# A change to a kernel

A Trainium2 kernel in Tile. Each change is traced through the code before it is run; then its result is given, and at the end why.

## The inputs

From the reference program:

~~~python
D_MODEL = 2048
BATCH = 1
SEQ = 512
DEPTH = 1
DEC_BATCH = 8
DEC_SEQ = 16
PAST_LEN = 512
CHUNK = 64
Q_BLOCK = 128
A_HEADS = 8
A_DK = 64
A_DV = 2 * A_DK
A_WIDTH = A_HEADS * A_DV
B_HEAD = 64
B_WIDTH = D_MODEL - A_WIDTH
B_HEADS = B_WIDTH // B_HEAD
W_RANK = 64
A_RANK = 64
G_RANK = 128
RW_COLS = 3 * B_WIDTH + W_RANK + A_RANK + G_RANK
RW_SPLITS = [B_WIDTH, 2 * B_WIDTH, 3 * B_WIDTH, 3 * B_WIDTH + W_RANK, 3 * B_WIDTH + W_RANK + A_RANK]
IN_COLS = 3 * A_WIDTH + RW_COLS
D_FF = 5632
FFN_CONV = 3
EPS = 1e-6
GN_EPS = 64e-5
kernel_name = 'hymba_diffattn_rwkv7_convffn_stream'
_first_inputs = setup_inputs
_narrow_inputs = setup_inputs
~~~

## The kernel

This version passes the check below. Parts that the changes do not touch are left out, as marked.

~~~python
import math
from contextlib import ExitStack
import concourse.bass as bass
import concourse.tile as tile
from concourse import mybir
from concourse._compat import with_exitstack
F32 = mybir.dt.float32
F16 = mybir.dt.float16
I32 = mybir.dt.int32
AF = mybir.ActivationFunctionType
ALU = mybir.AluOpType
AX = mybir.AxisListType
P = 128
D = 2048
KD = 16
TP = 512
NS = 8
TS = 16
T = TP + NS * TS
# ... lines 20 to 25 left out
HT = T // 2
# ... lines 27 to 38 left out
INV = 1.0 / (SW * SH)
# ... lines 40 to 70 left out
C_LM = 514
C_E16 = 516
NC = 532
C_ST = NC
C_DP = 0
C_DS = 64
C_SEL = 144
NST = 153
C_ID = NC + NST
def make_consts():
# ... lines 81 to 89 left out
    same = s[:, None] // 16 == t[None, :] // 16
# ... lines 91 to 96 left out
    st[:, C_DP:C_DP + 64] = (p % 64)[:, None] == np.arange(64)[None, :]
# ... lines 98 to 101 left out
    for g in range(2):
        stream = 4 * g + p // 32
        ok = stream[:, None] == (np.arange(P) // 16)[None, :]
        c[:, C_NEG + g * P:C_NEG + (g + 1) * P] = np.where(ok, 0.0, -1e30)
    c[:, C_LM] = p // 64
    c[:, C_LM + 1] = (p % 32) // 16
    c[:, C_E16:C_E16 + 16] = (p % 32)[:, None] == np.arange(16)[None, :]
    return c
class Interleave:
# ... lines 111 to 123 left out
    def start(self, banks):
        self.on = True
        self.free_at = {b: 0.0 for b in banks}
# ... lines 127 to 133 left out
    def op(self, e, cost):
# ... lines 135 to 140 left out
        q.append((s, s + cost))
# ... lines 142 to 145 left out
    def wait(self, us):
        if self.cur:
            self.cur.t = max(self.cur.t, self.clk) + us
    def spawn(self, gen, prio, t=None):
        if t is None:
            t = self.cur.t if self.cur else self.clk
        self.tasks.append(self.Task(gen, prio, t))
        self.tasks.sort(key=lambda z: z.prio)
    def take(self):
        b = min((b for b in self.free_at if b not in self.pinned), key=lambda b: self.free_at[b])
        self.pinned.add(b)
# ... lines 157 to 169 left out
    def resume(self, z):
# ... lines 171 to 183 left out
        try:
            z.want = z.gen.send(send) if w is not None or send is not None else next(z.gen)
# ... lines 186 to 210 left out
def layer_kernel(ctx: ExitStack, tc: tile.TileContext, xT, cT, vecs, consts, lamv, wada1, wada2,
# ... lines 212 to 215 left out
    def nm(s):
        uid[0] += 1
        return f"{s}_{uid[0]}"
    S = Interleave()
    MUL, ADD, SUB = ALU.mult, ALU.add, ALU.subtract
# ... lines 221 to 225 left out
    def mm(out, lhsT, rhs, start, stop):
        nc.tensor.matmul(out, lhsT, rhs, start=start, stop=stop, skip_group_check=True)
        n = free(out)
        if rhs.dtype == F16:
            S.pe(n / 2400 + 0.002)
        else:
            m = out.shape[0]
            S.pe(max(64, n) * 4 / 2400 / (4 if m <= 32 else 2 if m <= 64 else 1) + 0.005)
    def act(out, in_, func, scale=1.0, bias=0.0, accum=None):
        if accum is None:
            nc.scalar.activation(out, in_, func, scale=scale, bias=bias)
        else:
            nc.scalar.activation(out, in_, func, scale=scale, bias=bias, accum_out=accum)
        S.op("A", free(out) * 0.838e-3 + 0.09)
        if S.cur:
            S.cur.t += 0.13
# ... lines 242 to 244 left out
    def pt(out, a, b, op):
        nc.gpsimd.tensor_tensor(out, a, b, op)
        S.op("P", free(out) * 2.16e-3 + 0.13)
    def ts(out, a, s1, s2=None, op0=ALU.mult, op1=None):
        if op1 is None:
            nc.vector.tensor_scalar(out, a, s1, None, op0)
        else:
            nc.vector.tensor_scalar(out, a, s1, s2, op0, op1)
        S.op("V", free(out) * 0.55e-3 + 0.07)
    def stt(out, a, s, b, op0, op1):
        nc.vector.scalar_tensor_tensor(out, a, s, b, op0, op1)
        S.op("V", free(out) * 1.04e-3 + 0.07)
    def cpy(out, a, psum=False):
        nc.vector.tensor_copy(out, a)
        S.op("V", free(out) * (1.04e-3 if psum else 0.55e-3) + 0.07)
    def rec(out, a):
        nc.vector.reciprocal(out, a)
        S.op("V", free(out) * 6.5e-3 + 0.07)
    def rmax(out, a):
        nc.vector.reduce_max(out, a, axis=AX.X)
        S.op("V", free(a) * 1.04e-3 + 0.07)
# ... lines 266 to 271 left out
    cp = ctx.enter_context(tc.tile_pool(name="cp", bufs=1))
# ... lines 273 to 278 left out
    S.mk = bank
# ... lines 280 to 286 left out
    ident = cp.tile([P, P], F32, name="ident")
    ones = cp.tile([P, 1], F32, name="ones")
# ... lines 289 to 294 left out
    def split(hl, st, n, sw=SW):
        act(hl[:, 0, :n], st[:, :n], AF.Copy, scale=sw)
        stt(hl[:, 1, :n], st[:, :n], sw, hl[:, 0, :n], MUL, SUB)
# ... lines 298 to 300 left out
        pool, tag, bufs = wpools[uid[1] % len(wpools)]
# ... lines 302 to 304 left out
        pool, bufs = whpools[uid[2] % len(whpools)]
# ... lines 306 to 312 left out
    def gstep(ps, it, rhs, n0, n1, first, last):
# ... lines 314 to 318 left out
        mm(ps[:, :n], wh_, rl, False, False)
        mm(ps[:, :n], wl_, rh, False, last)
    def gemm(ps, order, rhs, n0, n1):
        for i, it in enumerate(order):
            gstep(ps, it, rhs, n0, n1, i == 0, i == len(order) - 1)
            S.pump()
    def rsqrt(out, src, pool, tag):
        shp = list(src.shape)
        y = pool.tile(shp, F32, tag=tag + "y", name=nm("rsy"))
        t = pool.tile(shp, F32, tag=tag + "t", name=nm("rst"))
        hx = pool.tile(shp, F32, tag=tag + "h", name=nm("rsh"))
        ts(t.bitcast(I32), src.bitcast(I32), 1, None, ALU.arith_shift_right)
        ts(y.bitcast(I32), t.bitcast(I32), -1, 0x5F3759DF, MUL, ADD)
        ts(hx, src, -0.5)
        for it in range(3):
            tt(t, y, y, MUL)
            tt(t, t, hx, MUL)
            stt(out if it == 2 else y, t, 1.5, y, ADD, MUL)
    def split_act(hl, src, n0, n1):
        act(hl[:, 0, n0:n1], src, AF.Copy)
        tt(hl[:, 1, n0:n1], src, hl[:, 0, n0:n1], SUB)
    def sv(ap2):
        return ap2.rearrange("p (s t) -> p s t", t=TS)
    def sb(v):
        return v.unsqueeze(2).broadcast_to([P, NS, TS])
    hT = ap_.tile([P, KD, 2, T], F16, tag="A", name="hT")
    def rh_h(k, part, n0, n1):
        return hT[:, k, part, n0:n1]
    START = (49, 48, 24, 32, 40)
    mix_pool = ctx.enter_context(ExitStack())
    mc = mix_pool.enter_context(tc.tile_pool(name="mc", bufs=1))
    cst = mc.tile([P, NC], F32, name="cst")
    vec = mc.tile([P, NV], F32, name="vec")
    cta = mc.tile([P, KD, 32], F32, name="cta")
    ssh = mc.tile([P, 26, NS], F32, name="ssh")
    sho = mc.tile([P, 26, 9], F32, name="sho")
    w0h = mc.tile([P, 8], F32, name="w0h")
    a0h = mc.tile([P, 8], F32, name="a0h")
    nkk_v = mc.tile([P, 8], F32, name="nkk_v")
    ka2 = mc.tile([P, 8], F32, name="ka2")
# ... lines 359 to 365 stand in the diff
        return lpa.tile([P, 1 + TP + NS * (TS + 1)], F32, tag="ext", bufs=3, name=nm("ext"))
    def ext_s(e):
        return e[:, 1 + TP:].rearrange("p (s t) -> p s t", t=TS + 1)
    def ext_mix(pool, e, idx, tag, x=None):
        es = ext_s(e)
        if x is None:
            x = pool.tile([P, T], F32, tag=tag, name=nm(tag))
        nc.gpsimd.memset(e[:, 0:1], 0.0)
        nc.gpsimd.tensor_copy(es[:, :, 0:1], ssh[:, idx, :].unsqueeze(2))
        nc.gpsimd.tensor_copy(sho[:, idx, 0:1], e[:, TP:TP + 1])
        nc.gpsimd.tensor_copy(sho[:, idx, 1:9].unsqueeze(2), es[:, :, TS:TS + 1])
        mu = vec[:, V_MU + idx:V_MU + idx + 1]
        if len(x.shape) == 2:
            xp, xsv, vp, vs = x[:, 0:TP], sv(x[:, TP:T]), lambda z: z, lambda z: z
        else:
            xp, xsv = x[:, 0:TP // 32], x[:, TP // 32:].rearrange("p b (u t) -> p b u t", t=TS)
            vp = lambda z: z.rearrange("p (b t) -> p b t", t=32)
            vs = lambda z: z.rearrange("p (b u) t -> p b u t", u=2)
        tt(xp, vp(e[:, 0:TP]), vp(e[:, 1:1 + TP]), SUB)
        tt(xsv, vs(es[:, :, 0:TS]), vs(es[:, :, 1:1 + TS]), SUB)
        stt(xp, xp, mu, vp(e[:, 1:1 + TP]), MUL, ADD)
        stt(xsv, xsv, mu, vs(es[:, :, 1:1 + TS]), MUL, ADD)
        return x
    first_ext = {}
    with ExitStack() as sx:
        sp = sx.enter_context(tc.tile_pool(name="sp", bufs=1))
        cin = sp.tile([P, KD, 9], F32, name="cin")
        cs0 = sp.tile([P, NST], F32, name="cs0")
        gsm = sp.tile([P, KD, 9], F32, name="gsm")
        shm = sp.tile([P, KD, 9], F32, name="shm")
        lam_in = sp.tile([P, 4, 64], F32, name="lam_in")
        xg = [sp.tile([P, XG, T], F32, name=f"x_{j}") for j in range(KD // XG)]
        xs = [xg[j // XG][:, j % XG, :] for j in range(KD)]
        nc.sync.dma_start(cin, cT)
        for j, z in enumerate(xg):
            nc.sync.dma_start(z, xT[:, XG * j:XG * j + XG, :])
        nc.scalar.dma_start(vec, vecs)
        nc.scalar.dma_start(ident, consts[:, C_ID:C_ID + P])
        nc.scalar.dma_start(cst, consts[:, 0:NC])
        nc.scalar.dma_start(cs0, consts[:, C_ST:C_ST + NST])
        nc.scalar.dma_start(lam_in, lamv)
        nc.scalar.dma_start(ssh, sshT)
        nc.vector.memset(ones, 1.0)
        nc.gpsimd.memset(cta, 0.0)
        cth = sp.tile([P, KD, 9], F32, name="cth")
        act(cth, cin, AF.Tanh, scale=0.5)
        ts(cth, cth, 0.5, 0.5, MUL, ADD)
# ... lines 413 to 420 left out
        for i in range(5):
            mm(stb[:, i:i + 1], acc[:, i * P:(i + 1) * P], ones[:, 0:1], True, True)
        ms = sp.tile([P, 5], F32, name="ms")
        rs = sp.tile([P, 5], F32, name="rs")
        ts(ms, stb[:, 0:5], 1.0 / D, EPS, MUL, ADD)
        rsqrt(rs, ms, sp, "rq")
        rb = sp.tile([P, T], F32, name="rb")
        for n0, n1 in HN:
            ps = bank(4 if n0 else 3)
            for i in range(n0 // P, n1 // P):
                mm(ps[:, i * P - n0:(i + 1) * P - n0], rs[:, i:i + 1].broadcast_to([P, P]), ident, True, True)
            cpy(rb[:, n0:n1], ps[:, :n1 - n0], psum=True)
        b1 = sp.tile([P, KD], F32, name="b1")
        g16 = sp.tile([P, KD], F32, name="g16")
        ts(b1, vec[:, V_BADA + 16:V_BADA + 32], 1.0, None, ADD)
        ts(g16, vec[:, V_GPM:V_GPM + KD], SH)
# ... lines 437 to 443 left out
        def modulation(j):
# ... lines 445 to 452 left out
            act(asb, ab, AF.Copy)
            mo = sB[:, P + 18 * j:P + 18 * j + 18]
            for q in range(2):
                mm(mo[:, 9 * q:9 * q + 9], asb[:, q * P:(q + 1) * P], cs0[:, C_SEL:C_SEL + 9], j == 0 and q == 0, True)
            ts(shm[:, j, :], mo[:, 0:9], vec[:, V_BADA + j:V_BADA + j + 1], SH, ADD, MUL)
            ts(gsm[:, j, :], mo[:, 9:18], b1[:, j:j + 1], g16[:, j:j + 1], ADD, MUL)
        def modulated(j):
# ... lines 460 to 462 left out
            act(hf[:, 0:TP], xn[:, 0:TP], AF.Identity, scale=gsm[:, j, 0:1], bias=shm[:, j, 0:1])
# ... lines 464 to 469 left out
                for i, ci in enumerate(cis):
                    nc.sync.dma_start(st[:, 512 * i:512 * i + 512], winT[ci, :, u * 512:u * 512 + 512])
                hl = whtile() if n == 1024 else sp.tile([P, 2, 512], F16, tag="wq", bufs=2, name=nm("wq"))
                split(hl, st, n)
                for i, ci in enumerate(cis):
                    units0[u, ci] = (hl, 4 * i)
        units_of(0)
        modulation(0)
        modulation(1)
        modulated(0)
        for j in range(KD):
            if j + 2 < KD:
                modulation(j + 2)
            if j + 1 < KD:
                modulated(j + 1)
            if j % 4 == 0 and j < 12:
                units_of(j // 4 + 1)
            for n, ci in enumerate(START):
                hl, kk = units0[j // 4, ci]
                kk += j % 4
                wh_, wl_ = hl[:, 0, kk * P:(kk + 1) * P], hl[:, 1, kk * P:(kk + 1) * P]
                for r in range(2):
                    o = pbank[ci][:, 0:TP] if r == 0 else sbank[ci]
                    n0, n1 = (0, TP) if r == 0 else (TP, T)
                    first = j == 0 and (r == 0 or n == 0)
                    mm(o, wh_, rh_h(j, 0, n0, n1), first, False)
                    mm(o, wh_, rh_h(j, 1, n0, n1), False, False)
                    mm(o, wl_, rh_h(j, 0, n0, n1), False, j == KD - 1)
        ts(w0h, vec[:, V_W0:V_W0 + 8], 0.5)
        ts(a0h, vec[:, V_A0:V_A0 + 8], 0.5)
        ts(nkk_v, vec[:, V_KK:V_KK + 8], -1.0)
        ts(ka2, vec[:, V_KA:V_KA + 8], 0.5)
        ts(kb2, ka2, -1.0, 1.0, MUL, ADD)
        ts(gsub, vec[:, V_GSUB:V_GSUB + 1], (1.0 - LAM_INIT) * SH)
        lpr = sp.tile([P, 2, 64], F32, name="lpr")
        lsm = sp.tile([P, 2], F32, name="lsm")
        tt(lpr, lam_in[:, 0:4:2, :], lam_in[:, 1:4:2, :], MUL)
        nc.vector.reduce_sum(lsm, lpr, axis=AX.X)
        act(lsm, lsm, AF.Exp)
        stt(lam, lsm[:, 0:1], LAM_INIT, lsm[:, 1:2], ADD, SUB)
# ... lines 510 to 518 stand in the diff
        def parts_of(hl, x):
            act(hl[:, 0], x, AF.Copy, scale=SH)
            stt(hl[:, 1], x, SH, hl[:, 0], MUL, SUB)
        for ci in START:
            e = ext_tile()
            act(e[:, 1:1 + TP], pbank[ci][:, 0:TP], AF.Copy, scale=INV)
            act(ext_s(e)[:, :, 1:TS + 1], sv(sbank[ci]), AF.Copy, scale=INV)
            first_ext[ci] = e
            if ci == 49:
                x = ext_mix(sp, e, ci - 24, "x49")
                act(x, x, AF.Tanh, scale=0.5)
                ts(x, x, 0.5, 0.5, MUL, ADD)
                parts_of(sg, x)
            elif ci == 48:
                x = ext_mix(sp, e, ci - 24, "x48")
                act(x[0:64, :], x[0:64, :], AF.Tanh)
                hl = sp.tile([P, 2, T], F16, name="twhl")
                parts_of(hl, x)
                for u in range(2):
                    for z in range(2):
                        o = 64 * (u ^ z)
                        nc.gpsimd.dma_start(tw[o:o + 64, z], hl[64 * z:64 * z + 64, u])
    whpools[:] = [(wp, WH)]
    lp = mix_pool.enter_context(tc.tile_pool(name="lp", bufs=1, reuse_waits="tile"))
    man = ctx.enter_context(ExitStack())
    man.enter_context(tc.manual_schedule(engines={mybir.EngineType.PE}))
    S.start([2, 3, 4, 5, 6, 7])
    gb = Rot([0, 1])
    fl = set()
    def in_chunk(ci, evac):
        us = [unit(winT[ci, :, u * 1024:(u + 1) * 1024], 1024) for u in range(2)]
        order = [(us[k // 8], k % 8, k) for k in range(KD)]
        for h, (n0, n1) in enumerate(HN):
            ps = gb()
            gemm(ps, order, rh_h, n0, n1)
            evac(h, n0, n1, ps)
    def rw_in(ci):
        e = ext_tile()
        def ev(h, n0, n1, ps):
            if h == 0:
                act(e[:, 1:385], ps[:, 0:384], AF.Copy, scale=INV)
            else:
                act(e[:, 385:513], ps[:, 0:128], AF.Copy, scale=INV)
                act(ext_s(e)[:, :, 1:TS + 1], sv(ps[:, 128:256]), AF.Copy, scale=INV)
        in_chunk(ci, ev)
        return e
    HS = (slice(0, 64), slice(64, 128))
# ... lines 566 to 572 left out
    zer = lp.tile([P, T], F32, tag="pts", name="zer")
# ... lines 574 to 581 left out
        for (n0, n1), ps in zip(HN, pst):
            fn(ps[:, :n1 - n0], n0, n1)
    mt_, direct = [], set()
    def mixed(k, n0, n1, src, tile_):
        if mt_:
            direct.add((k, n0))
# ... lines 588 to 597 left out
    def rwkv(c, er, ek, ev):
        if c:
            yield lambda: ("rest", c - 1, 1) in fl
# ... lines 601 to 606 left out
        fl.add(("ext", c))
        if c > 1:
            yield lambda: ("out", c - 2) in fl
# ... lines 610 to 618 left out
        S.wait(3.0 if c else W0[1])
        wl = lp.tile([P, 3, P], F16, tag="lora", name=nm("lora"))
        wg = lp.tile([P, 2, P], F16, tag="lorg", bufs=2, name=nm("lorg"))
        act(wl[:, 0:2], lw[:, 0:2], AF.Copy, scale=SW)
        for z in range(2):
            stt(wl[HS[z], 2], lw[HS[z], z], SW, wl[HS[z], z], MUL, SUB)
        act(wg[:, 0], lw[:, 2], AF.Copy, scale=SW)
        stt(wg[:, 1], lw[:, 2], SW, wg[:, 0], MUL, SUB)
        def lora_mm(ps, z, n0, n1):
            mm(ps, wl[:, z], tw[:, z, n0:n1], True, False)
            mm(ps, wl[HS[z], 2], tw[HS[z], z, n0:n1], False, True)
        pst = yield 2
        on_halves(pst, lambda ps, n0, n1: lora_mm(ps, 0, n0, n1))
        on_halves(pst, lambda ps, n0, n1: act(L1[:, n0:n1], ps, AF.Tanh, scale=0.5 * INV, bias=w0h[:, c:c + 1]))
        pst = yield 2
        on_halves(pst, lambda ps, n0, n1: lora_mm(ps, 1, n0, n1))
        on_halves(pst, lambda ps, n0, n1: act(th[:, n0 // 32:n1 // 32], v32(ps), AF.Tanh, scale=0.5 * INV, bias=a0h[:, c:c + 1]))
        ts(L1, L1, 1.0, None, ADD)
        yield 0
        cur, nxt = L1, L0
        for s in (1, 2, 4, 8):
            tt(v16(nxt)[:, :, s:], v16(cur)[:, :, s:], v16(cur)[:, :, :16 - s], ADD)
            cpy(v16(nxt)[:, :, :s], v16(cur)[:, :, :s])
# ... lines 642 to 646 left out
        act(Dc, L1, AF.Exp, scale=-0.5 * C_DEC)
        act(Rc, L1, AF.Exp, scale=0.5 * C_DEC)
        cpy(dcol[:, 0:16], Dc[:, 31:TP:32])
        cpy(dcol[:, 16:24], Dc[:, TP + 15:T:16])
        ts(v32(nk), xk, nkk_v[:, c:c + 1])
# ... lines 652 to 654 left out
        heads = cst[:, C_BONE:C_BONE + P:64]
# ... lines 656 to 658 left out
        ts(nrm, ssp[:, 0:10].rearrange("p (i h) -> p i h", h=2), 1e-24, None, ALU.max)
        for h in range(2):
            for q in range(4):
                rec(wrow[HB[h], q:20:4], nrm[QH[q], :, h])
        act(v32(t2), th, AF.Identity, scale=ka2[:, c:c + 1], bias=kb2[:, c:c + 1])
        tt(xk, xk, v32(t2), MUL)
        yield 0
        ts(th, th, 0.5, 0.5, MUL, ADD)
        stt(th, v32(nk), -1.0, th, MUL, MUL)
        yield 0
        stt(v32(t2), v32(xr), vec[:, V_RK + c:V_RK + c + 1], xk, MUL, MUL)
        def bonus():
            pst = yield 2
            on_halves(pst, lambda ps, n0, n1: mm(ps, cst[:, C_BONE:C_BONE + P], t2[:, n0:n1], True, True))
            on_halves(pst, lambda ps, n0, n1: tt(bo[:, n0:n1], xv[:, n0:n1], ps, MUL))
            fl.add(("bonus", c))
        S.spawn(bonus(), 1)
        S.spawn(chain(c, wg, dcol, bo), 0)
        for s in range(2):
            n3 = 2 * c + s - 3
            if n3 >= 0:
                yield lambda: ("cs", n3 // 2, n3 % 2) in fl
# ... lines 681 to 685 left out
            cpy(AR[:, 0:npb, 0:1], v32(nk[:, q0:q1])[:, :, 0:1])
            tt(AR[:, 0:npb, 1:32], v32(nk[:, q0:q1])[:, :, 1:32], v32(Dc[:, q0:q1])[:, :, 0:31], MUL)
            if s:
# ... lines 689 to 691 left out
                cpy(ARs[:, :, :, 0:1], nks[:, :, :, 0:1])
# ... lines 693 to 698 left out
            for i in range(NB):
                for h in range(2):
                    mm(pst[i // 5][HS[h], (i % 5) * 64:(i % 5) * 64 + 64], BT[HS[h], i, :], AR[HS[h], i, :], True, True)
            for i in range(NB):
                m = C_MP if i < npb else C_MS
                stt(GB[:, i, 0:64], pst[i // 5][:, (i % 5) * 64:(i % 5) * 64 + 64], wrow[:, NB * s + i:NB * s + i + 1],
                    cst[:, m:m + 64], MUL, MUL)
# ... lines 706 to 708 left out
            S.spawn(inverse(c, s, gd), 0)
# ... lines 710 to 718 left out
            for i in range(NB):
                for h in range(2):
                    mm(pst[i // 5][HS[h], (i % 5) * 64:(i % 5) * 64 + 64], BT[HS[h], i, :], ident[HS[h], HS[h]], True, True)
# ... lines 722 to 726 left out
            for i in range(NB):
                for h in range(2):
                    t0 = 32 * (NB * s + i)
                    mm(pst[i // 5][HK[h], (i % 5) * 64:(i % 5) * 64 + 64], xv[HS[h], t0:t0 + 32],
                       ident[HS[h], HS[h]], True, True)
            for u in range(2):
                for h in range(2):
                    act(VT[HK[h], 5 * u:5 * u + 5, :], pst[u][HK[h], 0:320].rearrange("p (b k) -> p b k", k=64), AF.Copy)
            if s:
                yield lambda: ("bonus", c) in fl
            fl.add(("rest", c, s))
            yield 0
    def inverse(c, s, gd):
        GB, VT = segs[c, s].GB, segs[c, s].VT
        td = tds[(2 * c + s) % 3]
        S.wait(IW[0])
        yield 0
        if c or s:
            yield lambda: ("inv", 2 * c + s - 1) in fl
# ... lines 746 to 754 left out
        S.wait(IW[1])
        yield 0
        for k in range(15):
# ... lines 758 to 760 left out
            pt(tv, X[:, k:k + 1, 0:m].broadcast_to([4 * NB, n, m]),
               AU[:, k, k + 1:16].unsqueeze(2).broadcast_to([4 * NB, n, m]), MUL)
            pt(X[:, k + 1:16, 0:m], X[:, k + 1:16, 0:m], tv, ADD)
            if k % YI == YI - 1:
                yield 0
        cpy(TU[:, 1], X.rearrange("p t j -> p j t"))
# ... lines 767 to 770 left out
        fl.add(("inv", 2 * c + s))
        S.wait(IW[2])
# ... lines 773 to 775 left out
        S.wait(IW[3])
# ... lines 777 to 782 left out
        for h in range(2):
            stt(UT[HB[h]], ps[HB[h], 0:160].rearrange("p (b j) -> p b j", j=16), cst[HB[h], C_LM + 1:C_LM + 2],
                cst[HB[h], C_E16:C_E16 + 16].unsqueeze(1).broadcast_to([32, NB, 16]), MUL, ADD)
# ... lines 786 to 789 left out
        for h in range(2):
            cpy(VT[HB[h], :, 0:16], ps[HB[h], 0:160].rearrange("p (b j) -> p b j", j=16), psum=True)
        yield lambda: ("rest", c, s) in fl
# ... lines 793 to 797 left out
        for u in range(2):
            for h in range(2):
                act(GB[HB[h], 5 * u:5 * u + 5, 32:128], pst[u][HB[h], 0:480].rearrange("p (b k) -> p b k", k=96), AF.Copy)
        fl.add(("seg", c, s))
    def first(sg_, i, pc, rhs_s, rhs_v, start):
        for h in range(2):
            mm(pc[HS[h]], sg_.AR[HS[h], i, :], rhs_s(h), start, False)
        for h in range(2):
            mm(pc[HB[h]], sg_.GB[HK[h], i, 0:32], rhs_v(h), False, True)
    def streams(c, dcol):
        sn = lp.tile([P, NS, 64], F32, tag="sn", name=nm("sn"))
        nc.sync.dma_start(sn, wkv0[c])
        yield lambda: ("seg", c, 1) in fl and ("yt", c) in fl
# ... lines 811 to 813 left out
        msk = cst[:, C_SM:C_SM + 2]
# ... lines 815 to 818 left out
        for q in range(4):
            first(sg_, 6 + q, pc[:, q], lambda h: sn[HS[h], 2 * q:2 * q + 2, :], lambda h: vrep[HK[h], q], q == 0)
# ... lines 821 to 823 left out
        S.wait(1.0)
        yield 0
        for q in range(4):
            for h in range(2):
                mm(p2[HS[h], q], GB[HS[h], 6 + q, 64:128], XV[HS[h], q], q == 0, True)
# ... lines 829 to 831 left out
        for q in range(4):
            for h in range(2):
                mm(pc[HK[h], q], GB[HS[h], 6 + q, 32:64], XV[HS[h], q], False, True)
        tm = lp.tile([P, 4, 64], F32, tag="ytm", name=nm("ytm"))
        ts(tm, pc[:, :, 1], msk[:, 1:2])
        for h in range(2):
            stt(ytk[QH[2 + h], 6:10, :], pc[HK[h], :, 0], msk[HK[h], 0:1], tm[HK[h]], MUL, ADD)
# ... lines 839 to 841 left out
        fl.add(("streams", c))
    def chain(c, wg, dcol, bo):
        if c:
            yield lambda: ("chain", c - 1) in fl and ("streams", c - 1) in fl
        S.spawn(streams(c, dcol), 1)
        St = lp.tile([P, 64], F32, tag="S", bufs=3, name=nm("S"))
        nc.gpsimd.memset(St, 0.0)
        yield lambda: ("seg", c, 0) in fl
        for b in range(16):
            s, i = divmod(b, NB)
            if i == 0 and s:
                fl.add(("cs", c, 0))
                yield lambda: ("seg", c, 1) in fl
# ... lines 855 to 862 left out
            first(sg_, i, pc, lambda h: St[HS[h], :], lambda h: VT[HK[h], i, :], b % 8 == 0)
            t0 = S.cur.t
            cpy(VT[HB[0], i, :], pc[HB[0]], psum=True)
            t1, S.cur.t = S.cur.t, t0
            act(VT[HB[1], i, :], pc[HB[1]], AF.Copy)
            S.cur.t = max(t1, S.cur.t)
            p2, = yield 1
            for h in range(2):
                mm(p2[HS[h], 0:64], GB[HS[h], i, 64:128], VT[HS[h], i, :], True, True)
            S2 = lp.tile([P, 64], F32, tag="S", bufs=3, name=nm("S"))
            stt(S2, St, dcol[:, b:b + 1], p2[:, 0:64], MUL, ADD)
            t_chain = S.cur.t
            for h in range(2):
                mm(pc[HK[h]], GB[HS[h], i, 32:64], VT[HS[h], i, :], False, True)
            S.cur.t = t_chain
            St = S2
            if b % 8 == 7:
                if b == 7:
                    if c:
                        yield lambda: ("gn", c - 1) in fl
                    ytks[c] = ytk = lp.tile([P, 10, 64], F32, tag="ytk", name=nm("ytk"))
                    fl.add(("yt", c))
# ... lines 885 to 889 left out
                for b0, b1, q, o in parts:
                    for h in range(2):
                        act(ytk[QH[q + h], o:o + b1 - b0, :], yb[HK[h], b0:b1, :], AF.Copy)
# ... lines 893 to 895 left out
        fl.add(("chain", c))
        yield lambda: ("streams", c) in fl
        fl.add(("cs", c, 1))
        if c:
            yield lambda: ("out", c - 1) in fl
# ... lines 901 to 905 left out
        ts(vs, vs, -1.0 / 64)
# ... lines 907 to 910 left out
        ts(vs, vs, 1.0 / 64, GN_EPS, MUL, ADD)
# ... lines 912 to 919 left out
        fl.add(("gn", c))
        act(ys, ys, AF.Identity, scale=vec[:, V_LNW + c:V_LNW + c + 1], bias=vec[:, V_LNB + c:V_LNB + c + 1])
# ... lines 922 to 928 left out
        on_halves(pst, lambda ps, n0, n1: stt(ys[:, n0:n1], ys[:, n0:n1], SH * INV, ps, MUL, MUL))
        yield 0
        mixed(8 + c, 0, T, ys, lambda: lp.tile([P, T], F32, tag="t3", name=nm("hl")).bitcast(F16))
        fl.add(("out", c))
# ... lines 933 to 935 left out
    def softmax(s_ps, n, pt, D_out, dmask, extra):
        mx = lp.tile([P, 2], F32, tag="mx", bufs=3, name=nm("mx"))
        sm = lp.tile([P, 2], F32, tag="sm", bufs=3, name=nm("sm"))
        rmax(mx[:, 0:1], s_ps)
        if extra is not None:
            rmax(mx[:, 1:2], extra)
            tt(mx[:, 0:1], mx[:, 0:1], mx[:, 1:2], ALU.max)
        ts(mx[:, 0:1], mx[:, 0:1], -0.125)
        act(pt[:, 0:n], s_ps, AF.Exp, scale=0.125, bias=mx[:, 0:1], accum=sm[:, 0:1])
        if extra is not None:
            act(pt[:, n:n + P], extra, AF.Exp, scale=0.125, bias=mx[:, 0:1], accum=sm[:, 1:2])
            tt(sm[:, 0:1], sm[:, 0:1], sm[:, 1:2], ADD)
        rec(sm[:, 0:1], sm[:, 0:1])
        ts(D_out, dmask, sm[:, 0:1])
        S.wait(1.1)
    def sub_norm(osb, n, tag):
        ssq = lp.tile([P, n], F32, tag="ssq" + tag, name=nm("ssq"))
        rr = lp.tile([P, n], F32, tag="rr" + tag, name=nm("rr"))
        for i in range(n):
            jk = lp.tile([P, P], F32, tag="jk", name=nm("jk"))
            act(jk, osb[:, i, :], AF.Square, accum=ssq[:, i:i + 1])
        ts(ssq, ssq, 1.0 / P, EPS, MUL, ADD)
        rsqrt(rr, ssq, lp, "aq" + tag)
        dgs = []
        for i in range(n):
            dg = lp.tile([P, P], F32, tag="dga" + tag, bufs=2, name=nm("dga"))
            ts(dg, ident, rr[:, i:i + 1])
            dgs.append(dg)
        S.wait(0.7)
# ... lines 965 to 968 left out
    def ring_fill(n):
        if n < len(ring_src):
# ... lines 971 to 973 left out
            ring.append((z, max(S.clk, S.cur.t if S.cur else 0.0) + 4.0))
    for n in range(RING):
        ring_fill(n)
    def attn_streams(h, qb, kT, vtk):
        osb = lp.tile([P, 2, P], F32, tag="osbs", name=nm("osbs"))
        for g in range(2):
            n0 = 16 * h + 8 * g
            spi, = yield ("pin", 1)
            sps = bank(spi)
            for i in range(4):
                while S.cur.t < ring[n0 + i][1]:
                    S.cur.t = ring[n0 + i][1]
                    yield 0
                mm(sps[32 * i:32 * i + 32, :], qb[:, 4 * g + i, :], ring[n0 + i][0], True, True)
                ring_fill(n0 + i + RING)
            sp2, = yield 1
            for i in range(4):
                mm(sp2[32 * i:32 * i + 32, 0:P], qb[:, 4 * g + i, :], kT[:, TP:T], True, True)
            nw = lp.tile([P, P], F32, tag="nw", name=nm("nw"))
            tt(nw, sp2[:, 0:P], cst[:, C_NEG + g * P:C_NEG + (g + 1) * P], ADD)
            pt = lp.tile([P, T], F32, tag="pts", name=nm("pts"))
            Dm = lp.tile([P, 80], F32, tag="Dms", name=nm("Dms"))
            softmax(sps, 512, pt, Dm, dsl, nw)
            S.unpin(spi)
            aps, = yield 1
            for k in range(5):
                mm(aps[:, k * 80:k * 80 + 80], pt[:, k * P:(k + 1) * P], Dm, True, True)
            aT = lp.tile([P, 5, 80], F32, tag="aTs", name=nm("aTs"))
            act(aT, aps[:, 0:400].rearrange("p (k q) -> p k q", q=80), AF.Copy)
            opi, = yield ("pin", 1)
            ops = bank(opi)
            for k in range(4):
                while S.cur.t < ring[n0 + 4 + k][1]:
                    S.cur.t = ring[n0 + 4 + k][1]
                    yield 0
                cvt = ring[n0 + 4 + k][0].rearrange("p (i d) -> p i d", d=P)
                for i in range(4):
                    mm(ops[32 * i:32 * i + 32, 0:P], aT[:, k, 16 * i:16 * i + 32], cvt[:, i, :], k == 0, False)
                ring_fill(n0 + 4 + k + RING)
            for i in range(4):
                mm(ops[32 * i:32 * i + 32, 0:P], aT[:, 4, 16 * i:16 * i + 32], vtk[:, 4, :], False, True)
            act(osb[:, g, :], ops[:, 0:P], AF.Copy)
            S.unpin(opi)
        dgs = sub_norm(osb, 2, "s")
        tp, = yield 1
        for i in range(2):
            mm(tp[:, i * P:(i + 1) * P], osb[:, i, :], dgs[i], True, True)
        om = lp.tile([P, NS * TS], F32, tag="oms", name=nm("oms"))
# ... lines 1022 to 1056 stand in the diff
            tp, = yield 1
            for i in range(2):
                mm(tp[:, i * P:(i + 1) * P], osb[:, i0 + i, :], dgs[i], True, True)
            act(om[:, i0 * P:(i0 + 2) * P], tp[:, 0:256], AF.Copy, scale=gsub[:, 0:1])
        mixed(h, 0, TP, om[:, 0:TP], lambda: lp.tile([P, TP], F32, tag="ptp0", name=nm("hlp")).bitcast(F16))
        fl.add(("ap", h))
    attended = lambda h: ("as", h) in fl and ("ap", h) in fl
    ALT = 6
    def attention(h, qb, qT, kT, vT):
        if h:
            yield lambda: attended(h - 1)
        vtk = lp.tile([P, 5, P], F32, tag="vtk", name=nm("vtk"))
        for i0, i1 in ((0, 4), (4, 5)):
            ps, = yield 1
            for i in range(i0, i1):
# ... lines 1072 to 1079 stand in the diff
    def attn_in(h):
        qb = qbd[h == ALT]
        if h == ALT:
            vT, kT, qT = (ext_tile()[:, 0:n] for n in (T, T, TP))
        else:
            qT = lp.tile([P, TP], F32, tag="qT", name=nm("qT"))
            kT = lp.tile([P, T], F32, tag="kT", name=nm("kT"))
            vT = lp.tile([P, T], F32, tag="vT", name=nm("vT"))
        def ev_q(hf, n0, n1, ps):
            if hf == 0:
                act(qT[:, 0:384], ps[:, 0:384], AF.Copy, scale=INV)
            else:
                act(qT[:, 384:512], ps[:, 0:128], AF.Copy, scale=INV)
                for m in range(2):
                    act(qb[HS[m], :, 16 * m:16 * m + 16], sv(ps[HS[m], 128:256]), AF.Copy, scale=INV)
        def ev_to(dst):
            def f(hf, n0, n1, ps):
                act(dst[:, n0:n1], ps[:, :n1 - n0], AF.Copy, scale=INV)
            return f
        in_chunk(16 + h, ev_to(vT))
        in_chunk(8 + h, ev_to(kT))
        in_chunk(h, ev_q)
        nc.gpsimd.dma_start(kTo[h], kT)
        nc.gpsimd.dma_start(vTo[h], vT)
        S.spawn(attention(h, qb, qT, kT, vT), 2)
    comps = [(0, ggm, V_GPO, "gt"), (1, shf, 0, "sh"), (2, gsf, V_GPF, "sc"), (3, ggf, V_GPOF, "gt")]
    def ada():
        S.wait(W0[0])
        yield 0
        for i, out, g_off, kind in comps:
            acc = lp.tile([P, 512], F32, tag="acc", name=nm("acc"))
            for k in range(KD):
                ws = []
                for u in range(2):
                    w = lp.tile([P, 1024], F32, tag="wa", bufs=2, name=nm("wa"))
                    nc.sync.dma_start(w, wada2[i, k, u])
                    ws.append(w)
                S.wait(6.0)
                ab, = yield 1
                for u in range(2):
# ... lines 1120 to 1122 left out
                if k == 0:
                    cpy(acc, ab, psum=True)
                else:
                    tt(acc, acc, ab, ADD)
                S.wait(3.0)
                yield 0
            tp, = yield 1
            for s in range(4):
                mm(tp[:, s * P:(s + 1) * P], acc[:, s * P:(s + 1) * P], ident, True, True)
# ... lines 1132 to 1134 left out
            if kind == "sh":
                ts(out, out, SH)
                continue
            if kind == "sc":
                ts(out, out, 1.0, SH, ADD, MUL)
            tt(out, out, vec[:, g_off:g_off + KD].unsqueeze(2).broadcast_to([P, KD, 9]), MUL)
        fl.add("ada")
    S.spawn(ada(), 3)
    S.spawn(rwkv(0, first_ext[24], first_ext[32], first_ext[40]), 0)
    nr, na = 1, 0
    while nr < 8 or na < 8:
        can_r = nr < 8 and ("ext", nr - 1) in fl
        can_a = na < min(8, nr) and (
            na == 0 or (("ext", 7) in fl if na == ALT else attended(na - 1 - (na == ALT + 1))))
        if can_r and (nr <= na + 1 or nr == na + 2 and not can_a):
            es3 = [rw_in(24 + nr), rw_in(32 + nr), rw_in(40 + nr)]
            S.spawn(rwkv(nr, *es3), 0)
# ... lines 1152 to 1159 left out
    mt_.append(mt)
    there = [k for k in range(KD) if ("out", k - 8) in fl or ("as", k) in fl and ("ap", k) in fl]
# ... lines 1162 to 1168 left out
    for n0, n1 in HF:
        for k in there:
            nc.sync.dma_start(mt[:, k, :, n0:n1], mxd[k][:, :, n0:n1])
    in_dram = {k: [z for z, f in (((0, TP), "ap"), ((TP, T), "as")) if (f, k) in fl] for k in KORD[NT:] if k < 8}
    for k, z in in_dram.items():
        for n0, n1 in z:
# ... lines 1175 to 1177 left out
    for hf in range(2):
        for j in range(NE):
            pi = None if hf == 0 and j < 2 else S.take()
            early[j, hf] = (orders[j], gb() if pi is None else bank(pi), pi)
# ... lines 1182 to 1197 left out
    class SumSq:
        def __init__(self, pool, tags=(("qa", 4), ("sq", 2), ("rbt", 2)), n=HT):
            self.pool, self.acc, self.tags, self.ps, self.n, self.nb = pool, None, tags, None, n, n // 64
        def tile(self, i):
            tag, bufs = self.tags[i]
            return self.pool.tile([P, self.n], F32, tag=tag, bufs=bufs, name=nm("sq"))
        def add(self, src):
            first = self.acc is None
            sq = self.tile(0 if first else 1)
            act(sq, src, AF.Square)
            if first:
                self.acc = sq
            else:
                nc.gpsimd.tensor_tensor(self.acc, self.acc, sq, ADD)
        def sum(self, ps, more=()):
            self.ps = ps
            z = [self.acc, *more]
            for n, sq in enumerate(z):
                for i in range(self.nb):
                    mm(ps[0:64, i:i + 1], sq[:, 64 * i:64 * i + 64], ones[:, 0:1], n == i == 0, n == len(z) - 1)
        def rstd(self, ps=None):
            if self.ps is None:
# ... lines 1220 to 1222 left out
            ts(ms, self.ps[0:64, 0:self.nb], 1.0 / D, EPS, MUL, ADD)
            rsqrt(rs, ms, self.pool, "nq")
            return rs
        def rows(self, ps, rs):
            for i in range(self.nb):
                mm(ps[:, 64 * i:64 * i + 64], rs[:, i:i + 1].broadcast_to([64, P]), ident[0:64, 0:64], True, True)
            rb = self.tile(2)
            act(rb, ps[:, :self.n], AF.Copy)
            return rb
    def gate_add(out, src, res, gg, n0, n1):
        p1 = min(n1, TP) - n0
        stt(out[:, 0:p1], src[:, 0:p1], gg[:, 0:1], res[:, 0:p1], MUL, ADD)
# ... lines 1235 to 1237 left out
    def split_neg(hi, lo, src):
        act(hi, src, AF.Copy, scale=-1.0)
        stt(lo, src, -1.0, hi, MUL, SUB)
    def form(i, k, src, pool=False):
        if i in (2, 5):
            split_neg(FB[:, i, k, 0], FB[:, i, k, 1], src)
        elif pool:
            act(FB[:, i, k, 0], src, AF.Copy)
            pt(FB[:, i, k, 1], src, FB[:, i, k, 0], SUB)
        else:
            split_act(FB[:, i, k], src, 0, HT)
    def post_mix(hf, sums):
        n0, n1 = HF[hf]
        xts = []
        def xload(j):
            xts.append(op.tile([P, HT], F32, tag="xt", bufs=8, name=nm("xt")))
# ... lines 1254 to 1256 left out
        S.wait(2.0)
# ... lines 1258 to 1264 left out
        for j in range(KD):
# ... lines 1266 to 1273 left out
            sums.add(m)
# ... lines 1275 to 1277 left out
        S.wait(0.0 if hf else 2.0)
# ... lines 1279 to 1284 left out
        if hf:
            def on(i, k):
                return pt if k in PQ[i] else tt
            def h2(i, k, m, j):
                on(i, k)(m, m, rb, MUL)
                act(m, m, AF.Identity, scale=gsf[:, j, 0:1], bias=shf[:, j, 0:1])
            for k in range(8):
# ... lines 1292 to 1296 left out
                else:
                    stt(b12, b12, gsf[:, k, 0:1], rb, MUL, MUL)
                    stt(b11, b12, c12, b11, ADD, SUB)
# ... lines 1300 to 1308 left out
            fl.add(("h2", 1))
            for k in range(8):
# ... lines 1311 to 1313 left out
                else:
                    stt(b12, b22, shf[:, k, 0:1], b12, SUB, SUB)
# ... lines 1316 to 1324 left out
            for k in range(8):
                b21, b22 = mo[:, 8 + k, HF[0][0]:HF[0][1]], parts(k)[2]
                pt(b21, b21, b22, SUB)
# ... lines 1328 to 1331 left out
        for j in range(KD):
# ... lines 1333 to 1336 left out
            act(m[:, 0:p1], m[:, 0:p1], AF.Identity, scale=gsf[:, j, 0:1], bias=shf[:, j, 0:1])
# ... lines 1338 to 1343 left out
        S.cur.t = max(S.eng["A"], S.eng["V"])
        yield 0
        fl.add(("h2", 0))
# ... lines 1347 to 1350 left out
    def out_done(j, hf, ps):
        n0, n1 = HF[hf]
        act(mo[:, j, n0:n1], ps[:, :HT], AF.Copy, scale=INV)
        sums[hf].add(mo[:, j, n0:n1])
    for hf, (n0, n1) in enumerate(HF):
        for j in range(NE):
# ... lines 1357 to 1361 left out
            if pi is not None:
                S.free_at[pi] = S.eng["A"]
                S.pinned.discard(pi)
    for hf, (n0, n1) in enumerate(HF):
# ... lines 1366 to 1373 left out
        S.spawn(post_mix(hf, sums[hf]), 1, S.eng["A"])
    def product(ps, hl, i, first, last):
        for k in range(8):
            gstep(ps, (hl, k, k), lambda k, part, n0, n1: FB[:, i, k, part, :], 0, HT, first and k == 0, last and k == 7)
# ... lines 1378 to 1392 left out
    def ahead_unit():
        ci, u, sw = loads.pop(0)
        hls.append(wsplit(wload(ci, u), sw))
# ... lines 1396 to 1400 left out
    S.drain(lambda: ("h2", 0) in fl)
    for m, u, gv in first_half:
# ... lines 1403 to 1406 left out
        act(ea[:, m, 2 * gv + u], ps[:, :HT], AF.Copy, scale=INV)
    for m, u in first_two:
# ... lines 1409 to 1411 left out
        act(ea[:, m, u], ps[:, :HT], AF.Copy, scale=INV)
    S.drain(lambda: ("h2", 1) in fl)
    for m, u, gv in first_half:
# ... lines 1415 to 1418 left out
        if u:
            c = ea[:, m, 2 * gv]
            stt(c, ps[:, :HT], INV, c, MUL, ADD)
# ... lines 1422 to 1425 left out
    fp = ctx.enter_context(tc.tile_pool(name="fp", bufs=1, reuse_waits="tile"))
# ... lines 1427 to 1437 left out
        pool, tag, bufs = wtags[t]
# ... lines 1439 to 1462 left out
    def seven(w, form, order, skip=()):
        banks = {}
        for b, i in order:
# ... lines 1466 to 1469 left out
            first = b not in banks
            ps = banks[b] if not first else banks.setdefault(b, fb())
# ... lines 1472 to 1479 left out
    def up_pair(m, e1, e2):
# ... lines 1481 to 1495 left out
        act(o2, next(prods)[:, :HT], AF.Copy, scale=INV)
        if there:
            p0 = ea[:, m, 0]
        else:
            p0 = half("p0")
            act(p0, next(prods)[:, :HT], AF.Copy, scale=INV)
        nc.gpsimd.tensor_tensor(o2, o2, p0, SUB)
        stt(o1, next(prods)[:, :HT], -INV, p0, MUL, ADD)
        if there:
            to_first(lambda o, r, v: nc.gpsimd.tensor_copy(o, v(ea[:, m, 1, r])), e1)
        else:
            a = next(prods)
            to_first(lambda o, r, v: act(o, v(a[:, r]), AF.Copy, scale=INV), e1)
        stt(o2, next(prods)[:, :HT], INV, o2, MUL, ADD)
        stt(o1, next(prods)[:, :HT], -INV, o1, MUL, ADD)
        b = next(prods)
        to_first(lambda o, r, v: stt(o, v(b[:, r]), INV, v(p0[:, r]), MUL, SUB), e2)
# ... lines 1513 to 1517 left out
    def down_pair(j, w, forms, first, last, prep):
# ... lines 1519 to 1521 left out
        def add(o, first=False, by=INV):
            if first:
                act(o, next(prods)[:, :HT], AF.Copy, scale=by)
            else:
                stt(o, next(prods)[:, :HT], by, o, MUL, ADD)
        add(f22, first)
        add(f22, by=-INV)
        add(f22)
        add(f11, first)
        prep()
        add(f22)
        add(f12, first)
        add(f21, first)
        if last:
            nc.gpsimd.tensor_tensor(f12, f12, f22, SUB)
            nc.gpsimd.tensor_tensor(f21, f22, f21, SUB)
    def forms_of(fm, odd, ze, zo, fd):
# ... lines 1539 to 1541 left out
        def whole(i, x):
            act(fm[:, i, 0], x, AF.Copy)
            tt(fm[:, i, 1], x, fm[:, i, 0], SUB)
        def pieces(i, z):
            for x, r, v in first_parts(z):
                act(v(fm[:, i, 0, r]), x, AF.Copy)
# ... lines 1548 to 1573 left out
    def gated(sec, m):
        m0, n, hist, last2 = sec
        es2 = []
        for gv in range(2):
# ... lines 1578 to 1581 left out
            es2.append(e)
        up_pair(m0 + m, *es2)
        z = []
        for gv, e in enumerate(es2):
# ... lines 1586 to 1592 left out
            act(zv, e[:, 0:ZW], AF.Copy, scale=cw[0])
            stt(zv, e[:, 1:1 + ZW], cw[1], zv, MUL, ADD)
            stt(zv, e[:, 2:2 + ZW], cw[2], zv, MUL, ADD)
            z.append(zt)
        zg = z[0][:, 0:ZW]
        act(zg, zg, AF.Silu)
        stt(zg, zg, SH, z[1][:, 0:ZW], MUL, MUL)
# ... lines 1600 to 1605 left out
    for si, npair in enumerate(SECS):
        acts = []
        m0 = sec[0]
        for i in range(npair):
# ... lines 1610 to 1612 left out
            if si == len(SECS) - 1:
# ... lines 1614 to 1618 left out
                act(sv(ah[:, 0, TP:T]), zz, AF.Copy)
                tt(sv(ah[:, 1, TP:T]), zz, sv(ah[:, 0, TP:T]), SUB)
                acts.append(ah)
                continue
            if i % 2 == 0:
                fm = fp.tile([P, 7, 2, HT], F16, tag="act", bufs=3, name=nm("act"))
                acts.append(fm)
# ... lines 1626 to 1632 left out
        def down_units(j):
            n = npair * P
            hl = kept.get(j)
            if hl is None:
# ... lines 1637 to 1645 left out
        if f is None:
            f = ap_.tile([P, KD, T], F32, tag="A", name="f")
        if si < len(SECS) - 1:
            ws = [down_weights(j, m0, npair) for j in range(2)]
            def prep(j):
                if j + 2 < KD // 2:
                    ws.append(down_weights(j + 2, m0, npair))
            for j in range(KD // 2):
                down_pair(j, ws[j], acts, si == 0, si == len(SECS) - 2, lambda: prep(j))
        else:
# ... lines 1656 to 1660 left out
            def y_out(h, j):
# ... lines 1662 to 1664 left out
                (pt if j in YP[h] else tt)(fj, fj, x1[:, j, n0:n1], ADD)
                nc.sync.dma_start(yT[:, j, n0:n1], fj)
            for h, (n0, n1) in enumerate(HL):
                sq = SumSq(fp, (("fe", 3), ("z", 3), ("rbt", 1)), n1 - n0)
                for j in range(KD):
# ... lines 1670 to 1673 left out
                    stt(fj, ps[:, :n1 - n0], INV, fj, MUL, ADD)
                    if h == 0 or j < KD - 1:
                        sq.add(fj)
                    else:
                        last = fp.tile([P, n1 - n0], F32, tag="p0", bufs=2, name=nm("sql"))
                        act(last, fj, AF.Square)
                    p1 = min(n1, TP) - n0
                    act(fj[:, 0:p1], fj[:, 0:p1], AF.Copy, scale=ggf[:, j, 0:1])
                    if n1 > TP:
                        pt(sv(fj[:, p1:]), sv(fj[:, p1:]), sb(ggf[:, j, 1:9]), MUL)
# ... lines 1684 to 1687 left out
            sq.sum(fb(), [last])
# ... lines 1689 to 1691 left out
def _layout(inp):
# ... lines 1693 to 1701 left out
    for n in ("w0", "a0", "k_k", "k_a", "r_k", "ln_x_w", "ln_x_b"):
        rows.append(f(n).reshape(8, P))
    rows.append(f("g_subln").reshape(1, P))
# ... lines 1705 to 1745 left out
def kernel(**inputs):
# ... lines 1747 to 1754 left out
    for name, a in lay.items():
        arrays[f"in_{name}"] = a
        args.append(nc.dram_tensor(f"in_{name}", a.shape, _mybir.dt.from_np(a.dtype), kind="ExternalInput").ap())
    for name, shape in _OUTS:
        args.append(nc.dram_tensor(f"out_{name}", shape, _mybir.dt.float32, kind="ExternalOutput").ap())
# ... lines 1760 to 1763 left out
~~~

## The check

Each version is built for the chip and then run in the instruction-level simulator with its race detector on. The run must end, and the outputs must be finite and agree with the reference within bounds. A version can fail by a data race, a semaphore race, a deadlock, NaN or inf, wrong values, a read of memory that it has not written, or a refusal by the build. The simulator fills memory that was never written with NaN and refuses most reads of bytes that still belong to an earlier tile. Tile gives a tile its slot at its first write; tiles of one tag take their slots in the order in which the code first writes them, while other ready work may be reordered; a deadlock over slots is found when the kernel is built.

## Change 1, to the kernel above

~~~diff
--- before.py
+++ after.py
@@ -359,7 +359,7 @@
     kb2 = mc.tile([P, 8], F32, name="kb2")
     gsub = mc.tile([P, 1], F32, name="gsub")
     lam = mc.tile([P, 1], F32, name="lam")
-    dpl = mc.tile([P, 64], F32, name="dpl")
+    nlam = mc.tile([P, 1], F32, name="nlam")
     dsl = mc.tile([P, 80], F32, name="dsl")
     lpa = mix_pool.enter_context(tc.tile_pool(name="lpa", bufs=1))
     def ext_tile():
@@ -510,9 +510,8 @@
         lco = sp.tile([P, 2], F32, name="lco")
         lam1 = sp.tile([P, 1], F32, name="lam1")
         ts(lam1, lam, -1.0, -1.0, MUL, ADD)
-        for j in range(2):
-            stt(lco[:, j:j + 1], cst[:, C_LM + j:C_LM + j + 1], lam1, ones[:, 0:1], MUL, ADD)
-        ts(dpl, cs0[:, C_DP:C_DP + 64], lco[:, 0:1])
+        stt(lco[:, 1:2], cst[:, C_LM + 1:C_LM + 2], lam1, ones[:, 0:1], MUL, ADD)
+        ts(nlam, lam, -1.0)
         ts(dsl, cs0[:, C_DS:C_DS + 80], lco[:, 1:2])
         sg = lpa.tile([P, 2, T], F16, name="SG")
         tw = lpa.tile([P, 2, T], F16, name="TW")
@@ -1022,35 +1021,61 @@
         act(sv(om), tp[:, 0:256].rearrange("p (s t) -> p s t", t=32)[:, :, 0:16], AF.Copy, scale=gsub[:, 0:1])
         mixed(h, TP, T, om, lambda: lp.tile([P, 2 * NS * TS], F16, tag="hls", name=nm("hls")))
         fl.add(("as", h))
-    def attn_prompt(h, g, osb, qT, kT, vtk):
-        for q in range(g, 8, 2):
-            n = 64 * (q + 1)
-            sps, = yield 1
+    neg = lp.tile([P, 64], F32, name="neg")
+    nc.vector.memset(neg, -1e30)
+    def attn_prompt(h, osb, qT, kT, vtk):
+        NQ = TP // P
+        def scores(j, banks):
+            n = P * (j + 1)
+            s = [banks[0][:, 0:n], banks[-1][:, 512 - n:512]]
+            for u in range(2):
+                for m in range(2):
+                    r = u ^ m
+                    o, n1 = P * j + 64 * r, n - 64 * (1 - r)
+                    mm(s[m][HS[r], 0:n1], qT[HS[m], o:o + 64], kT[HS[m], 0:n1], True, True)
+                    if r == 0:
+                        mm(s[m][HS[0], n1:n], ident[HS[m], HS[m]], neg[HS[m], :], True, True)
+            return s
+        def soft(j, s):
+            n = P * (j + 1)
+            mx = lp.tile([P, 2], F32, tag="mx", bufs=3, name=nm("mx"))
+            sm = lp.tile([P, 2], F32, tag="sm", bufs=3, name=nm("sm"))
+            rr = lp.tile([P, 3], F32, tag="rrp", bufs=2, name=nm("rrp"))
+            pts = []
             for m in range(2):
-                mm(sps[HS[m], 0:n], qT[HS[m], 64 * q:64 * q + 64], kT[HS[m], 0:n], True, True)
-            pt = lp.tile([P, 512], F32, tag=f"ptp{g}", name=nm("ptp"))
-            Dm = lp.tile([P, 64], F32, tag=f"Dmp{g}", name=nm("Dmp"))
-            softmax(sps[:, 0:n], n, pt, Dm, dpl, None)
-            aps, = yield 1
-            nkt = (n + 127) // P
-            for k in range(nkt):
-                kw = min(P, n - k * P)
-                mm(aps[0:kw, k * 64:k * 64 + 64], pt[:, k * P:k * P + kw], Dm, True, True)
-            aT = lp.tile([P, 4, 64], F32, tag=f"aTp{g}", name=nm("aTp"))
-            full = n // P
-            if full:
-                cpy(aT[:, 0:full, :], aps[:, 0:full * 64].rearrange("p (k q) -> p k q", q=64), psum=True)
-            if full < nkt:
-                cpy(aT[0:64, full, :], aps[0:64, full * 64:full * 64 + 64], psum=True)
-            r = HS[q % 2]
-            ops, = yield 1
-            for k in range(nkt):
-                kw = min(P, n - k * P)
-                mm(ops[r, 0:P], aT[0:kw, k, :], vtk[0:kw, k, :], k == 0, k == nkt - 1)
-            act(osb[r, q // 2, :], ops[r, 0:P], AF.Copy)
-        fl.add(("apq", h, g))
+                rmax(mx[:, m:m + 1], s[m])
+                ts(mx[:, m:m + 1], mx[:, m:m + 1], -0.125)
+                pt = lp.tile([P, 512], F32, tag=f"ptp{m}", name=nm("ptp"))
+                act(pt[:, 0:n], s[m], AF.Exp, scale=0.125, bias=mx[:, m:m + 1], accum=sm[:, m:m + 1])
+                pts.append(pt[:, 0:n])
+            rec(rr[:, 0:2], sm)
+            stt(rr[:, 2:3], sm[:, 0:1], nlam, rr[:, 1:2], MUL, MUL)
+            stt(pts[0], pts[1], rr[:, 2:3], pts[0], MUL, ADD)
+            S.wait(1.1)
+            return pts[0], rr
+        def values(j, ops, aT, rr):
+            for k in range(j + 1):
+                mm(ops, aT[:, k, :], vtk[:, k, :], k == 0, k == j)
+            act(osb[:, j, :], ops, AF.Copy, scale=rr[:, 0:1])
+        s = scores(0, (yield 1))
+        last = None
+        for j in range(NQ):
+            pt, rr = soft(j, s)
+            b, *sb_ = yield (2, 3, 3, 2)[j]
+            if last is not None:
+                values(j - 1, b[:, 384:512] if j < 3 else sb_[0][:, 0:P], *last)
+            for k in range(j + 1):
+                mm(b[:, k * P:(k + 1) * P], pt[:, k * P:(k + 1) * P], ident, True, True)
+            aT = lp.tile([P, NQ, P], F32, tag="aTp", name=nm("aTp"))
+            act(aT[:, 0:j + 1, :], b[:, 0:(j + 1) * P].rearrange("p (k q) -> p k q", q=P), AF.Copy)
+            last = aT, rr
+            if j + 1 < NQ:
+                s = scores(j + 1, sb_)
+        ops, = yield 1
+        values(NQ - 1, ops[:, 0:P], *last)
+        fl.add(("apq", h))
     def attn_prompt_end(h, osb):
-        yield lambda: ("apq", h, 0) in fl and ("apq", h, 1) in fl
+        yield lambda: ("apq", h) in fl
         om = ext_tile() if h == ALT else lp.tile([P, T], F32, tag="vT", name=nm("om"))
         for i0 in (0, 2):
             dgs = sub_norm(osb[:, i0:i0 + 2, :], 2, "p")
@@ -1072,8 +1097,7 @@
                 mm(ps[:, (i - i0) * P:(i - i0 + 1) * P], vT[:, i * P:(i + 1) * P], ident, True, True)
             act(vtk[:, i0:i1, :], ps[:, 0:(i1 - i0) * P].rearrange("p (i d) -> p i d", d=P), AF.Copy)
         osb = lp.tile([P, 4, P], F32, tag="osbp", name=nm("osbp"))
-        for g in range(2):
-            S.spawn(attn_prompt(h, g, osb, qT, kT, vtk), 2)
+        S.spawn(attn_prompt(h, osb, qT, kT, vtk), 2)
         S.spawn(attn_prompt_end(h, osb), 2)
         S.spawn(attn_streams(h, qb, kT, vtk), 2)
         yield 0
~~~

### Trace

**Step 1. The hunks.**
- Hunk 1: tile `dpl` [P,64] in `mc` becomes `nlam` [P,1].
- Hunk 2: `lco[:, 0:1]` and `dpl` are no longer written; `lco[:, 1:2]` and `nlam` are.
- Hunk 3: adds `neg` in `lp`. `attn_prompt` goes from two tasks per head to one with four 128-row blocks. Tags `ptp0`/`ptp1` stay, `Dmp*` go, `aTp0/1` become `aTp`, and `rrp` (bufs 2) is new. PSUM is requested as 1, then 2, 3, 3, 2, then 1 banks. The flag is `("apq", h)`.
- Hunk 4: one spawn instead of two.

**Step 2. `nlam`, `lco`, `dpl`.** Does anything still read a byte that is no longer written? `dsl` reads only `lco[:, 1:2]`, which is written two lines earlier. The printed use of `dpl` was in the removed `softmax(...)` call. `ts(nlam, lam, -1.0)` follows `stt(lam, lsm[:, 0:1], LAM_INIT, lsm[:, 1:2], ADD, SUB)`, so `lam` is written by then. `nlam` is a [P,1] per-partition scalar, a legal VectorE operand.

**Step 3. `neg` and the mask.** `nc.vector.memset(neg, -1e30)` fills all 128 partitions before any task is spawned. For j=0, n=128: r=0 gives o=0, n1=64; r=1 gives o=64, n1=128. The r=0 product fills columns 0:64 and `ident[HS[m], HS[m]]` times `neg[HS[m], :]` fills 64:128, so all of `s[m]` is written. For j=3, n=512: r=0 covers 0:448 and the mask 448:512; r=1 covers 0:512. Rows 64q see 64(q+1) keys, as before. No unwritten column reaches `rmax`.

**Step 4. The arithmetic.** `rr[:, 2]` is sm0·(−lam)/sm1. The combination is p0 + p1·rr2, and `values` scales by 1/sm0. The result is p0/sm0 − lam·p1/sm1, the same quantity that `Dm` produced. The transpose yields [keys, q], and `values` multiplies it by `vtk[:, k, :]` to give [q, d]. The old destination was `osb[r, q // 2]`; block j puts token 128j+p at `osb[p, j]`, which agrees.

**Step 5. SBUF slots.** Can a one-slot tag be rewritten too early?
- `ptp0` of block j+1 is first written in `soft(j+1)`, after the transposes of block j were emitted.
- `aTp` of j+1 is written after `values(j)` in the same trip, since `values(j - 1, ...)` precedes `lp.tile(... tag="aTp")`.
- `rr` of j is read after `soft(j+1)` has written its own, so two are live, and `bufs=2` covers it.
- `mx` and `sm` are taken and consumed inside one call with no yield.

No slot cycle appears.

**Step 6. Banks across yields.** `scores(j + 1, sb_)` is followed by `soft(j+1)` with no yield between, so the scores are read before the banks go back. Widths: j=0 uses one bank, columns 0:128 and 384:512; j=1 one bank, 0:256 and 256:512; j=2 and j=3 two banks. At j=1 and 2 `values` uses columns 384:512 of `b` and the transposes at most 0:384. Its accumulation group ends before the transposes' `start` clears the bank's bits, so no partial sum is lost. At j=3 the transposes fill `b`, and `values(2)` uses `sb_[0]`. How `resume` finds three unpinned banks is in left-out lines.

**Step 7. TensorE writes inside one score bank.** Each product contracts 64 rows `HS[m]` (its row tile) and outputs 64 partitions `HS[r]` (its column tile), r = u^m. For j=0, `banks` has one entry, so `banks[0]` and `banks[-1]` are the same bank X. Issue order:
1. u=0, m=0, r=0: rows 0-63, output partitions 0-63, columns 0:64; then the mask, columns 64:128.
2. u=0, m=1, r=1: rows 64-127, output partitions 64-127, columns 384:512.
3. u=1, m=0, r=1: rows 0-63, output partitions 64-127, columns 0:128.
4. u=1, m=1, r=0: rows 64-127, output partitions 0-63, columns 384:448; then its mask, 448:512.

Items 2 and 3 are neighbours on the queue. They use disjoint row groups, and both write partitions 64-127 of bank X.

Does queue order separate them? The Trainium skill's TensorE page says matmuls on distinct row groups run concurrently, starting about 4 ns apart, though they start and finish in program order. Its PSUM page says different row tiles may not access one bank at the same time and that software must synchronise them. It also says disjoint columns of the same bank and quadrant still collide, with error 1004 or wrong sums.

**Step 8. Is there an ordering edge?** `mm` issues only `nc.tensor.matmul(...)`. No other engine's instruction stands between items 2 and 3. Tile gives two TensorE instructions queue order only, which does not suffice across row tiles, and `manual_schedule` on PE keeps the printed order. Nothing waits for item 2 before item 3.

j=1 repeats it: `sb_` has one bank, `s[0]` is columns 0:256 and `s[1]` 256:512, and the second and third products again share partitions 64-127 across row tiles. At j=2 and j=3, `banks[0]` takes only m=0 and `banks[-1]` only m=1, so each bank holds one row tile and the conflict is absent.

**Step 9. The removed form.** `mm(sps[HS[m], 0:n], qT[HS[m], ...], kT[HS[m], 0:n], ...)` paired row half m with output half m, so concurrent products fell in different quadrants. The printed recurrence does the same, for example `pst[i // 5][HS[h], ...]` from `BT[HS[h], i, :]`. The crossed pairing in a shared bank is therefore new.

**Step 10. Other engines and flags.** `rmax`, `Exp` and the copies touch PSUM from VectorE or ScalarE, and Tile serialises two different engines on one bank of a tensor. The stt on `pts` reads SBUF only, all starting at partition 0. `attn_prompt_end` waits for `("apq", h)`, which is added after `values(NQ - 1, ...)`. Space: `aTp` stays 2 KiB in total, `Dmp` frees 512 bytes, and `neg` costs 256.

**Step 11. Weighing.** Values, masks, slots and flags close. The open finding is step 7: at j=0 and j=1, two unordered TensorE writes from different row tiles meet in one bank and the same quadrants. It is met at the first prompt block of head 0. The remaining doubt is whether the detector treats neighbouring row tiles as concurrent; if it does not, the version should pass. The forecast is a data race of the PSUM-bank kind.

Verdict before the run: it fails with a data race (chance of passing: 42 in 100).

### Result

The version was refused by the build.

~~~text
AssertionError: In a pool, same tags must have the same bufs, align_bytes and offset, but bufs 1 != 2 or align_bytes 32 != 32 or offset None != None for rrp
  line 200, in pump: self.resume(z)
  line 185, in resume: z.want = z.gen.send(send) if w is not None or send is not None else next(z.gen)
  line 1081, in attn_prompt_end: dgs = sub_norm(osb[:, i0:i0 + 2, :], 2, "p")
  line 952, in sub_norm: rr = lp.tile([P, n], F32, tag="rr" + tag, name=nm("rr"))
~~~

## Trying a fix

The message refuses two tiles of tag `rrp` in one pool: bufs 1 against 2, with `align_bytes` and offset equal. The 1 belongs to `rr = lp.tile([P, n], F32, tag="rr" + tag, name=nm("rr"))` in `sub_norm`, which `attn_prompt_end` calls with "p", so the tag becomes `rrp` with the bufs=1 of pool `lp`. The 2 comes from the added line in `soft`, `tag="rrp", bufs=2`, which runs earlier, before `("apq", h)` is set. Step 1 calls `rrp` new and misses the composed name. The prompt softmax can take its own tag and keep two slots there, since `values` reads the old `rr` after the next `soft` in the code. Renaming it there leaves `sub_norm` alone. The other tags composed with `"p"`, `ssqp`, `aqpy`, `aqpt`, `aqph` and `dgap`, match no added tag.

~~~diff
--- before.py
+++ after.py
@@ -1041,5 +1041,5 @@
             mx = lp.tile([P, 2], F32, tag="mx", bufs=3, name=nm("mx"))
             sm = lp.tile([P, 2], F32, tag="sm", bufs=3, name=nm("sm"))
-            rr = lp.tile([P, 3], F32, tag="rrp", bufs=2, name=nm("rrp"))
+            rr = lp.tile([P, 3], F32, tag="rrsoft", bufs=2, name=nm("rrsoft"))
             pts = []
             for m in range(2):
~~~

With its own tag the softmax tile keeps two slots, and `sub_norm` has its single-slot `rrp` back. Padding makes the two slots 64 bytes per partition; with the 256 of `neg` that stays under the 512 freed by `Dmp0` and `Dmp1`. The refusal came before any simulation, so the crossed row tiles of steps 7 and 8, or the request for three banks, may still fail. The row-tile conflict is the main doubt. Chance of passing: 57 in 100.

The patched version failed with a data race.

~~~text
PsumBankConflict: PSUM bank conflict (core 0): PE WRITE(ps_235_1979) and the earlier PE WRITE(ps_235_1979) both use PSUM bank 4, partitions 64-95, and nothing orders them: the earlier instruction is PE instruction #1930 and engine PE is only synchronized with PE instructions through #1832. PSUM collision: two Tensor Engine matmuls from different row tiles (stationary operands at SBUF partitions 64 and 0, tiling mode 64x64) write the same PSUM bank quadrant (partitions 64-127 and 64-127) without ordering. The PE array runs different row tiles of one tiling mode concurrently; on trn2 this is NRT error 1004 (PSUM_COLLISION) at 4 or more fp32 columns per matmul and silently wrong sums at 1-2 columns. Order the two with a semaphore wait, or put them on different banks. (neuron-cc's scheduler fences such pairs, in a pass concourse does not run; Tile serializes the accesses to each PSUM bank.)
[cut]
~~~

### A second try, on top of the first

The first fault is gone: the build passes, and the conflict that it hid now shows, the one that steps 7 and 8 found. Two PE writes to one tile, `ps_235_1979`, meet in bank 4, partitions 64-95, from stationary operands at SBUF partitions 64 and 0; the text after the message is cut. In `scores`, `s[m][HS[r], 0:n1]` takes rows `HS[m]` into partitions `HS[r]`. With one bank, u=0, m=1 and u=1, m=0 are such a pair: both have r=1. At j=0 `(yield 1)` supplies that one bank; at j=1 the 2 of `(2, 3, 3, 2)` leaves `sb_` with one. A repair must give each m its own bank. Uncrossing the halves would break the row layout that the added `stt` on `pts` needs.

~~~diff
--- before.py
+++ after.py
@@ -1058,9 +1058,9 @@
                 mm(ops, aT[:, k, :], vtk[:, k, :], k == 0, k == j)
             act(osb[:, j, :], ops, AF.Copy, scale=rr[:, 0:1])
-        s = scores(0, (yield 1))
+        s = scores(0, (yield 2))
         last = None
         for j in range(NQ):
             pt, rr = soft(j, s)
-            b, *sb_ = yield (2, 3, 3, 2)[j]
+            b, *sb_ = yield (3, 3, 3, 2)[j]
             if last is not None:
                 values(j - 1, b[:, 384:512] if j < 3 else sb_[0][:, 0:P], *last)
~~~

With two banks `banks[0]` takes only m=0 and `banks[-1]` only m=1, masks included, so one row tile writes each bank in every block. Transposes and `values` contract all 128 rows, away from the scores. Three banks at once were already granted at j=1 and j=2 in a version that built. What remains is the changed bank rotation and values that no finished run has confirmed; both look like small risks. Chance of passing: 84 in 100.

The patched version passed the check.

The passing run confirms both edits in the tested order: the new tag lets the build through, and a bank for each m removes the PSUM conflict; the patched version was not run on a chip. The patch cures both faults. The second try said that a repair must give each m its own bank; that is too strict, since the message also allows a semaphore wait between the two writes. How `resume` picks the banks of one request stands in left-out lines, so that they are distinct is not shown in the printed code. The patch gives up only the sharing of one score bank in blocks 0 and 1, which now ask for one bank more. Block 0 and block 1 were not tested apart.

## Why change 1 failed

The build message states the first rule: same tags in one pool must have the same bufs. Before the change `sub_norm` alone, among the printed lines, made that tag in `lp`, so nothing disagreed.

The second rule, from the PSUM page of the Trainium skill, is that software must order two row tiles of one tiling mode that write one bank and quadrant; the message shows that queue order does not order them. The removed form kept each row half in its own output quadrants.

On a chip. The build refuses this version, so no program exists and nothing reaches a chip.

The trace in hindsight. Step 1 went wrong where it says "`rrp` (bufs 2) is new". Step 5 counted the live tiles of `rr` rightly, but its "`bufs=2` covers it" rests on that mistake, because the build does not accept two slots under this tag. Step 11 repeats the mistake where it counts the slots among the points that close. Expanding `tag="rr" + tag` with the printed call's `"p"` would have shown the clash before the run.

Steps 7 and 8 hold: once the build passed, the simulator reported the conflict that they describe, which also settles the doubt of step 11 about the detector. The verdict was right that the version fails but named the fault that comes second, since a build refusal precedes any race. The patched version puts each m in its own bank.

To carry over. When a change adds a tagged tile to an existing pool, list every tag in that pool, with those that helpers build by concatenation expanded, and where two strings agree compare `bufs`, `align_bytes` and offset. A build refusal can hide a race, so keep a race found by reading on the list after the build is mended.
